# A change to a kernel

A Trainium2 kernel in raw Bass. Each change is traced through the code before it is run; then its result is given, and at the end why.

## The inputs

From the reference program:

~~~python
D_MODEL = 1024
BATCH = 1
SEQ = 1024
DEPTH = 1
DEC_BATCH = 8
DEC_SEQ = 1
PAST_LEN = 2048
PAGE_SIZE = 128
RW_HEADS = 8
RW_HEAD = 64
RW_WIDTH = RW_HEADS * RW_HEAD
DECAY_LORA = 64
AAA_LORA = 64
GATE_LORA = 128
RW_COLS = 3 * RW_WIDTH + DECAY_LORA + AAA_LORA + GATE_LORA
RW_GN_EPS = 1e-5 * RW_HEAD * RW_HEAD
DA_HEADS = 4
DA_QK = 64
DA_V = 2 * DA_QK
DA_QK_WIDTH = 2 * DA_HEADS * DA_QK
DA_V_WIDTH = DA_HEADS * DA_V
DA_COLS = 2 * DA_QK_WIDTH + DA_V_WIDTH
GATE_COLS = 2 * D_MODEL
IN_COLS = RW_COLS + DA_COLS + GATE_COLS
D_FF = 128 * ((8 * D_MODEL // 3 + 127) // 128)
ROPE_THETA = 10000.0
Q_BLOCK = 128
NORM_EPS = 1e-6
F32 = jnp.float32
kernel_name = "rwkv7_diffattn_macaron_hybrid_step"
~~~

The reference program's inputs, by name, type and shape:

~~~text
x_prompt: float32 [1, 1024, 1024]
x_sample: float32 [8, 1, 1024]
cache_k: float32 [1, 160, 128, 8, 64]
cache_v: float32 [1, 160, 128, 4, 128]
state_wkv: float32 [1, 8, 8, 64, 64]
state_shift: float32 [1, 8, 1792]
page_table: int32 [8, 16]
ffn1_norm: float32 [1, 1024]
ffn1_up: float32 [1, 1024, 5632]
ffn1_down: float32 [1, 2816, 1024]
mix_norm: float32 [1, 1024]
w_in: float32 [1, 1024, 5376]
gate_bias: float32 [1, 2048]
rw_mu: float32 [1, 1792]
rw_w0: float32 [1, 512]
rw_w2: float32 [1, 64, 512]
rw_a0: float32 [1, 512]
rw_a2: float32 [1, 64, 512]
rw_g2: float32 [1, 128, 512]
rw_k_k: float32 [1, 512]
rw_k_a: float32 [1, 512]
rw_r_k: float32 [1, 8, 64]
rw_ln_w: float32 [1, 512]
rw_ln_b: float32 [1, 512]
da_lq1: float32 [1, 64]
da_lk1: float32 [1, 64]
da_lq2: float32 [1, 64]
da_lk2: float32 [1, 64]
da_subln: float32 [1, 512]
w_proj_a: float32 [1, 512, 1024]
w_proj_b: float32 [1, 512, 1024]
w_out: float32 [1, 1024, 1024]
ffn2_norm: float32 [1, 1024]
ffn2_up: float32 [1, 1024, 5632]
ffn2_down: float32 [1, 2816, 1024]
final_norm: float32 [1024]
~~~

## The kernel

This version passes the check below. Parts that the changes do not touch are left out, as marked.

~~~python
import concourse.bass as bass
from concourse import mybir
from concourse.alu_op_type import AluOpType as ALU
from contextlib import ExitStack
import math
import numpy as np
F32 = mybir.dt.float32
F32R = mybir.dt.float32r
I32 = mybir.dt.int32
ACT = mybir.ActivationFunctionType
AX = mybir.AxisListType.X
ds = bass.ds
P = 128
D = 1024
KT = D // P
NP = 1024
NS = 8
NT = NP + NS
NCH = 3
CH = NT // NCH
# ... lines 21 to 23 left out
RW_COLS = 3 * RW + 256
ZT = RW_COLS // P
HP = 4
QT0, VT0, GT0 = ZT, ZT + 2 * HP, ZT + 3 * HP
GT = 2 * KT
C = 128
NC = NP // C
MID = C // 2
# ... lines 32 to 34 left out
EPS = 1e-6
GN_EPS = 1e-5 * 64 * 64
# ... lines 37 to 43 stand in the diff
ROW = {}
NROWS = 0
for _name, _n in PARAMS:
    ROW[_name] = NROWS
    NROWS += _n
# ... lines 49 to 57 stand in the diff
    CONST_AT[_name] = NCONST
    NCONST += _n
def shape_constants():
    table = np.zeros((P, NCONST), np.float32)
    r = np.arange(P)
    def put(name, a):
        table[:, CONST_AT[name]:CONST_AT[name] + a.shape[1]] = a
    put("ident", np.eye(P))
    put("ones", np.ones((P, P)))
    put("block_ones", (r[:, None] // 64 == r[None, :] // 64) * 1.0)
    put("top_ones", (r[:, None] < 64) * np.ones((P, P)))
    put("bottom_ones", (r[:, None] >= 64) * np.ones((P, P)))
# ... lines 70 to 78 stand in the diff
        half = 2 << l
        put(f"level{l}", ((s // (2 * half) == t // (2 * half)) & (s // half % 2 == 0) & (t // half % 2 == 1)) * 1.0)
# ... lines 81 to 99 left out
LINES = [
# ... lines 101 to 105 left out
    [("k_saved", 16 * HP), ("b_back", 16 * HP)], [("k_stored0", 16 * HP), ("kp_back", 16 * HP)],
# ... lines 107 to 136 stand in the diff
    "vector": ["w_split0", "w_split1", "psum_free0", "psum_free1"],
    "tensor": ["unit_done0", "unit_done1"],
}
class Events(dict):
# ... lines 141 to 153 left out
    def make(self, name):
        return self.ctx.enter_context(self.nc.semaphore("s_" + name))
# ... lines 156 to 158 left out
    def at(self, name, n):
        return self[name], n + self.base.get(name, 0)
def build(nc, A):
    ctx = ExitStack()
    with ctx:
        ev = Events(nc, ctx)
# ... lines 165 to 167 left out
        def at(name, cols, offset=None, dt=F32):
            if offset is None:
                offset = place[0]
                place[0] = (place[0] + cols * 4 + 31) // 32 * 32
            return nc.alloc_sbuf_tensor_at(name, [P, cols], dt, offset=offset)
# ... lines 173 to 177 left out
        def tiles(name, first, n, dt=F32):
# ... lines 179 to 194 left out
        span = at("mid_decay", HP * NC)[:, :].rearrange("p (h c) -> p h c", h=HP)
# ... lines 196 to 203 left out
        def K(name, n=None):
            width = n or dict(CONST_COLS)[name]
            first = CONST_AT[name]
            if first >= CONST_AT[LOOP_CONSTS]:
                first -= CONST_AT[LOOP_CONSTS]
                return masks[:, first:first + width]
            return const[:, first:first + width]
# ... lines 211 to 248 left out
        Rf, Kf, Vf = tiles("r_mix", 28, HP), tiles("k_new", 12, HP), tiles("v_mix", 36, HP)
        KKn = tiles("kk", 16, HP)
        Bf = tiles("b_vec", 20, HP)
        CUM = tiles("cum_y", 4, HP)
# ... lines 253 to 259 left out
        def work(n):
            for p in pools:
                if p[1] + n <= p[0].shape[1]:
# ... lines 263 to 279 stand in the diff
        dg = cols("row_diag", 8, 5 * 512).rearrange("p (v b j) -> p v b j", v=5, b=NS)
# ... lines 281 to 295 left out
        PS = ctx.enter_context(nc.psum_tensor("ps", [P, 8, 512], F32))
# ... lines 297 to 300 left out
        def ps4(bank, first=0, n=64):
            return PS[:, bank, first:first + HP * n].rearrange("p (h n) -> p h n", h=HP)
        def rows(name):
            src = A[name].rearrange("l h n -> l (h n)") if name == "rw_r_k" else A[name]
# ... lines 305 to 345 left out
        def bc(a, n):
# ... lines 347 to 352 stand in the diff
            return T[:, t % 2, 0:KT * n].rearrange("p (k n) -> p k n", k=KT)
        def settle(eng):
            if eng is nc.scalar:
                nc.scalar.activation(idle[:, 0:1], idle[:, 1:2], ACT.Copy)
            else:
                nc.gpsimd.tensor_tensor(idle[:, 2:3], idle[:, 1:2], idle[:, 1:2], ALU.add)
# ... lines 359 to 373 stand in the diff
        @block.sync
        def _(sp):
            def load_unit(s, c, src, nk=KT, second=None):
                sp.wait_ge(*ev.at(f"w_split{s}", c))
                h = HP
                sp.dma_start(stg[s][:, 0:h, :], src[:, 0:h]).then_inc(ev[f"w_loaded{s}"], 16)
# ... lines 380 to 456 left out
        def _(pool):
# ... lines 458 to 503 left out
                    nc.gpsimd.tensor_tensor(zm[:, 1:NP], z[:, 0:NP - 1], z[:, 1:NP], ALU.subtract).then_inc(ev["z_diff"], 1)
# ... lines 505 to 516 left out
                        nc.gpsimd.tensor_tensor(bh, bh, kkh, ALU.mult).then_inc(ev["b_made"], 1)
                        nc.gpsimd.tensor_tensor(kf[:, h, :], kf[:, h, :], fac, ALU.mult).then_inc(ev["kp_made"], 1)
# ... lines 519 to 534 left out
            pool.wait_ge(*ev.at("z_stored0", 16 * ring_before(ZT)))
            pool.wait_ge(*ev.at("z_stored1", 16 * ring_before(ZT + 1)))
            pool.wait_ge(*ev.at("z_rows_stored", 32))
            for dst, src, done in ((KKn, kk_save, "kk_back"), (Bf, b_save, "b_back"), (Kf, kp_save, "kp_back"),
# ... lines 539 to 574 stand in the diff
            pool.wait_ge(*ev.at("state_new", HP))
# ... lines 576 to 578 left out
            pool.wait_ge(*ev.at("ya_split", HP))
# ... lines 580 to 600 left out
        def _(act):
# ... lines 602 to 704 left out
            def side_move(i, k, kind, a, j):
                act.wait_ge(*ev.at("side_made", i + 1))
                src, third = PS[:, 6 + i % 2, :], slice(j * CH, (j + 1) * CH)
# ... lines 708 to 732 left out
                if kind == "back":
                    now = slice(3 * j * P, 3 * j * P + 3 * P if j < 2 else NT)
# ... lines 735 to 821 left out
            def decays(c):
                if c:
                    act.wait_ge(*ev.at("ck_rt", c))
                    act.wait_ge(*ev.at("cum_back1", 16))
                for h in range(HP):
                    last = sc.activation(Pb[:, h, :], CUMX[h][:, c, :], ACT.Exp, scale=LOGDECAY)
                last.then_inc(ev["ck_p"], 1)
                for h in range(HP):
                    last = sc.activation(Pinv[:, h, :], CUMX[h][:, c, 1:C + 1], ACT.Exp, scale=-LOGDECAY)
                last.then_inc(ev["ck_p"], 1)
# ... lines 832 to 858 stand in the diff
                act.wait_ge(*ev.at("y_var", h + 1))
                sc.activation(rstd, rstd, ACT.Sqrt).then_inc(ev["y_root"], 1)
                act.wait_ge(*ev.at("y_final", h + 1))
                sc.activation(YA[0][:, h, :], T[:, 0, :], ACT.Copy).then_inc(ev["ya_high"], 1)
# ... lines 863 to 888 left out
        def _(dve):
            ev.prime(dve, "vector")
            v = nc.vector
            def in_turn(instruction):
                dve.drain()
# ... lines 894 to 984 left out
            def rope(dst, u):
                s = u % 2
                for b in range(4):
                    src, to = slice(32 * b, 32 * b + 32), slice(32 * (b ^ 1), 32 * (b ^ 1) + 32)
# ... lines 989 to 1008 left out
                    in_turn(v.tensor_copy(vsam[:, h, :], T[:, s, NP:NT]).then_inc(ev["vsam_made"], 1))
# ... lines 1010 to 1019 left out
            def q_diag(b):
                if b:
                    dve.wait_ge(*ev.at("side_made", SIDE_AT["q", b - 1, 0]))
                in_turn(v.tensor_tensor(Qdg.rearrange("p (h n) -> p h n", h=HP), over_heads(K("ident")),
                                bc(qsam[:, :, b:b + 1], P), ALU.mult).then_inc(ev["q_diag"], 1))
# ... lines 1025 to 1033 left out
            def decay_sums(h):
                dve.wait_ge(*ev.at("side_moved", SIDE_AT["w", h, 2]))
                in_turn(v.tensor_copy(wsam[:, h, :], run[:, NP:NT]).then_inc(ev["wsam_made"], 1))
                for c in range(NC + 1):
                    now = run[:, max(0, c * C - MID):min(NP, c * C + MID)]
                    done = v.tensor_tensor_scan(now, K("ones", C if 0 < c < NC else MID), now, 0.0, ALU.mult, ALU.add)
# ... lines 1040 to 1060 left out
                in_turn(v.tensor_tensor(kkh, kkh, fac, ALU.mult).then_inc(ev["kk_made"], 1))
# ... lines 1062 to 1079 left out
                    in_turn(v.tensor_copy(zlast[:, :, m:m + 1], z[:, NP - 1:NT].unsqueeze(2)).then_inc(ev["z_last"], 1))
# ... lines 1081 to 1125 left out
                    in_turn(v.tensor_tensor(Wp, two[:, 0], two[:, 1], ALU.subtract).then_inc(ev["s_weights"], 1))
                    two = sexp.rearrange("p (n a) -> p a n", a=2)
                    in_turn(v.tensor_tensor(wself, two[:, 0], two[:, 1], ALU.subtract).then_inc(ev["s_weights"], 1))
# ... lines 1129 to 1141 left out
                in_turn(v.tensor_tensor(diag, diag, K("causal").unsqueeze(1).broadcast_to([P, 2, P]), ALU.add))
# ... lines 1143 to 1156 left out
                in_turn(v.scalar_tensor_tensor(p1, p1, inv[:, 0:1], p2, ALU.mult, ALU.subtract).then_inc(ev["w_ready"], 1))
                if qi >= 4:
                    dve.wait_ge(*ev.at("w_trans_hi", step + 1 - 4 * HP))
                    in_turn(v.tensor_copy(wT[s][:, 512:n], PS[:, 5, 0:n - 512]).then_inc(ev["w_hi_moved"], 1))
# ... lines 1161 to 1170 left out
            dve.wait_ge(*ev.at("o_sums", 1))
            in_turn(v.tensor_scalar(ch3(rmix[0:HP]), dense[0][0:HP], 1.0 / P, EPS, ALU.mult, ALU.add).then_inc(ev["o_mean"], 1))
# ... lines 1173 to 1211 stand in the diff
            dve.wait_ge(*ev.at("w_sample", 1))
            for h in range(HP):
                for n, vec in enumerate((KKn[:, h, NP:NT], wsam[:, h, :], Bf[:, h, NP:NT], Kf[:, h, NP:NT], Rf[:, h, NP:NT])):
                    in_turn(v.tensor_tensor(dg[:, n], K("ident_stack").unsqueeze(1).broadcast_to([P, NS, 64]),
                                    vec.unsqueeze(2).broadcast_to([P, NS, 64]), ALU.mult).then_inc(ev["row_diag"], 1))
# ... lines 1217 to 1233 left out
                in_turn(v.scalar_tensor_tensor(ch3(t0), dense[0], -1.0 / 64, ch3(y), ALU.mult, ALU.add).then_inc(ev["y_centred"], 1))
                dve.wait_ge(*ev.at("y_sq_sum", h + 1))
                in_turn(v.tensor_scalar(ch3(rstd), dense[1], 1.0 / 64, GN_EPS, ALU.mult, ALU.add).then_inc(ev["y_var"], 1))
# ... lines 1237 to 1245 left out
                in_turn(v.tensor_tensor(ch3(t0), ch3(t0), dense[1], ALU.mult).then_inc(ev["y_final"], 1))
                dve.wait_ge(*ev.at("ya_high", h + 1))
                in_turn(v.tensor_tensor(YA[1][:, h, :], t0, YA[0][:, h, :].bitcast(F32), ALU.subtract).then_inc(ev["ya_split"], 1))
# ... lines 1249 to 1268 left out
                    in_turn(v.tensor_tensor(ch3(T[:, 0, :]), ch3(ga), dense[0], ALU.mult).then_inc(ev["merge_a_free"], 1))
# ... lines 1270 to 1272 left out
                    in_turn(v.tensor_tensor(T[:, 0, :], T[:, 0, :], T[:, 1, :], ALU.add).then_inc(ev["merge_full"], 1))
# ... lines 1274 to 1302 left out
        def _(pe):
            ev.prime(pe, "tensor")
            mm = nc.tensor.matmul
# ... lines 1306 to 1361 left out
            nc.tensor.transpose(PS[:, 5, 0:NROWS], prow[0:NROWS, :], K("ident")[0:NROWS, 0:NROWS])
            nc.tensor.transpose(PS[:, 5, P:P + NS * ZT], srow[0:NS * ZT, :], K("ident")[0:NS * ZT, 0:NS * ZT])\
# ... lines 1364 to 1447 left out
                        last = nc.tensor.transpose(out[0:NS, h * P:(h + 1) * P], (vsam if a else ksam)[:, h, :], K("ident"))
# ... lines 1449 to 1457 left out
                    last = nc.tensor.transpose(out[0:9 * ZT, 0:P], flat(zlast), K("ident"))
# ... lines 1459 to 1554 left out
            for h in range(HP):
                pe.wait_ge(*ev.at("o_sq", h + 1))
                for j in range(NCH):
                    last = mm(dense[0][0:HP, j], osel[:, HP * h:HP * h + HP], osq[:, h, j * CH:(j + 1) * CH],
                              start=(h == 0), stop=(h == HP - 1))
# ... lines 1560 to 1656 stand in the diff
            last.then_inc(ev["wkv_trans"], 1)
            pe.wait_ge(*ev.at("ck_y_out", NC))
            pe.wait_ge(*ev.at("wkv_made", 1))
            for h in range(HP):
                pe.wait_ge(*ev.at("row_diag", 5 * h + 5))
# ... lines 1662 to 1718 left out
                    last = nc.tensor.transpose(PSf[0:n, b + k * P:b + (k + 1) * P], X[:, k, t * P:t * P + n], K("ident"))
# ... lines 1720 to 1730 left out
def kernel(**inputs):
# ... lines 1732 to 1737 left out
    for name in _INS:
        a = _np.ascontiguousarray(inputs[name])
        arrays["in_" + name] = a
        A[name] = nc.dram_tensor("in_" + name, a.shape, _mybir.dt.from_np(a.dtype), kind="ExternalInput").ap()
    for name, a in zip(("const_table", "const_rotary", "const_fresh"), shape_constants()):
        arrays[name] = _np.ascontiguousarray(a)
        A[name] = nc.dram_tensor(name, a.shape, F32, kind="ExternalInput").ap()
    for name, shape in _OUTS:
        A[name] = nc.dram_tensor("out_" + name, shape, F32, kind="ExternalOutput").ap()
# ... lines 1747 to 1749 left out
~~~

## The check

Each version is built for the chip and then run in the instruction-level simulator with its race detector on. The run must end, and the outputs must be finite and agree with the reference within bounds. A version can fail by a data race, a semaphore race, a deadlock, NaN or inf, wrong values, a read of memory that it has not written, or a refusal by the build. The simulator fills memory that was never written with NaN and refuses most reads of bytes that still belong to an earlier tile.

## Change 1, to the kernel above

~~~diff
--- before.py
+++ after.py
@@ -37,7 +37,7 @@
 LAM_INIT = 0.8 - 0.6 * math.exp(0.0)
 SCALE = 64 ** -0.5
 LOGDECAY = -math.exp(-0.5)
-LEVELS = 6
+LEVELS = 5
 PARAMS = [("ffn1_norm", 8), ("mix_norm", 8), ("ffn2_norm", 8), ("final_norm", 8), ("gate_bias", 16),
           ("rw_mu", ZT), ("rw_w0", 4), ("rw_a0", 4), ("rw_k_k", 4), ("rw_k_a", 4), ("rw_r_k", 4),
           ("rw_ln_w", 4), ("rw_ln_b", 4), ("da_subln", 4)]
@@ -49,9 +49,9 @@
 ROW["lambda"] = NROWS
 NROWS += 2
 CONST_COLS = [("ident", 128), ("ones", 128), ("block_ones", 128), ("top_ones", 128), ("bottom_ones", 128),
-              ("causal", 128), ("ident_stack", 64), ("strict_neg", 128), ("strict", 128), ("incl", 128),
-              ("pair_ts_neg", 128), ("pair_st", 128)] + [(f"level{l}", 128) for l in range(LEVELS)]
-LOOP_CONSTS = "strict_neg"
+              ("causal", 128), ("ident_stack", 64), ("strict", 128), ("incl", 128), ("strict_neg", 64),
+              ("pair_ts_neg", 64), ("pair_st", 64)] + [(f"level{l}", 64) for l in range(LEVELS)]
+LOOP_CONSTS = "strict"
 CONST_AT = {}
 NCONST = 0
 for _name, _n in CONST_COLS:
@@ -70,9 +70,10 @@
     put("causal", np.where(r[None, :] <= r[:, None], 0.0, -1e30))
     put("ident_stack", (r[:, None] % 64 == np.arange(64)[None, :]) * 1.0)
     s, t = r[:, None], r[None, :]
-    put("strict_neg", (s < t) * -1.0)
     put("strict", (s < t) * 1.0)
     put("incl", (s <= t) * 1.0)
+    s, t = s % 64, t[:, :64]
+    put("strict_neg", (s < t) * -1.0)
     put("pair_ts_neg", ((s // 2 == t // 2) & (s > t)) * -1.0)
     put("pair_st", ((s // 2 == t // 2) & (s < t)) * 1.0)
     for l in range(LEVELS):
@@ -107,30 +108,30 @@
     [("k_stored1", 16 * HP), ("r_back", 16 * HP)], [("row_stored", 32), ("v_back", 16 * HP)],
     [("pages_loaded", 16), ("masks_loaded", 16), ("x_back", 32)], [("z_rows_stored", 32), ("wkv_stored", 16)],
     [("state_stored", 16 * NS)],
-    [("x_moved0", 9), ("kv_moved0", 8), ("probs_made", 64), ("ck_t1_moved", 96), ("y_sq", HP)],
+    [("x_moved0", 9), ("kv_moved0", 8), ("probs_made", 64), ("ck_t1_moved", NC * LEVELS), ("y_sq", HP)],
     [("x_moved1", 9), ("kv_moved1", 8), ("w_lo_moved", 32), ("ck_p", 16), ("y_root", HP)],
     [("x_high", 9), ("side_moved", NSIDE), ("o_moved", 32), ("ck_tok_moved", 24), ("ya_high", HP)],
-    [("x_squared", 9), ("lam_exp", 1), ("z_act", 2), ("s_exp", 2), ("osum_moved", NS), ("ck_r_moved0", NC), ("yb_high", HP)],
-    [("rstd_moved", 3), ("kk_scaled", HP), ("o_sq", HP), ("ck_u_moved0", NC), ("merge_high", KT)],
-    [("kk_sq", HP), ("ck_y_out", NC), ("y_moved1", 4)], [("o_root", 1)],
+    [("x_squared", 9), ("lam_exp", 1), ("z_act", 2), ("s_exp", 2), ("osum_moved", NS), ("ck_r_moved", NC), ("yb_high", HP)],
+    [("rstd_moved", 3), ("kk_scaled", HP), ("o_sq", HP), ("ck_u_moved", 2 * NC), ("merge_high", KT)],
+    [("kk_sq", HP), ("ck_y_out", NC), ("y_moved1", 4)], [("o_root", 1), ("ck_lo_moved", NC)],
     [("tok_clear", 1), ("par_moved", 2), ("lam_prod", 1), ("x_scaled", 9), ("rope_done", 8), ("z_place", ZT), ("neg_max", 32),
-     ("ck_lt", 16), ("row_diag", 5 * HP), ("yb_full", HP), ("merge_full", KT), ("y_moved0", 5)],
-    [("x_low", 9), ("vsam_made", HP), ("z_last", ZT), ("w_ready", 32), ("ck_l_read", 16), ("state_new", HP), ("yb_split", HP),
+     ("ck_lt", NC), ("row_diag", 5 * HP), ("yb_full", HP), ("merge_full", KT), ("y_moved0", 5)],
+    [("x_low", 9), ("vsam_made", HP), ("z_last", ZT), ("w_ready", 32), ("ck_aka", NC), ("state_new", HP), ("yb_split", HP),
      ("merged", KT)],
     [("ksam_made", 1), ("s_self_prod", 1), ("s_max_part", 1), ("s_shifted", 2), ("s_sum_part", 1),
-     ("s_weights", 2), ("o_sample", NS), ("o_mean", 1), ("ck_x", 16), ("wkv_made", 1), ("y_centred", HP)],
-    [("q_diag", NS), ("w_hi_moved", 16), ("ck_ak", 16), ("y_var", HP)],
-    [("wsam_made", HP), ("ck_arb", 16), ("bonus_prod", HP)], [("run_made", HP), ("ck_x_level", 80), ("y_final", HP)],
-    [("kk_made", HP), ("ck_y_level", 96), ("ya_split", HP), ("merge_a_free", KT)], [("z_mixed", ZT), ("ck_r_moved1", NC)],
-    [("norm_inverse", HP), ("ck_u_moved1", NC)],
-    [("x_trans", 18), ("kv_trans", 16), ("scores_done", 32), ("ck_gram", 24), ("rows_made", HP), ("o_spread", HP), ("y_trans", 9)],
+     ("s_weights", 2), ("o_sample", NS), ("o_mean", 1), ("ck_x", NC), ("wkv_made", 1), ("y_centred", HP)],
+    [("q_diag", NS), ("w_hi_moved", 16), ("ck_akr", NC), ("y_var", HP)],
+    [("wsam_made", HP), ("ck_arb", NC), ("bonus_prod", HP)], [("run_made", HP), ("ck_x_level", NC * (LEVELS - 1)), ("y_final", HP)],
+    [("kk_made", HP), ("ck_y_level", NC * LEVELS), ("ya_split", HP), ("merge_a_free", KT)], [("z_mixed", ZT), ("ck_r_full", NC)],
+    [("norm_inverse", HP), ("ck_s", NC + 1)],
+    [("x_trans", 18), ("kv_trans", 16), ("scores_done", 32), ("ck_blocks", 2 * NC), ("rows_made", HP), ("o_spread", HP), ("y_trans", 9)],
     [("par_trans", 1), ("rstd_rows", 2), ("lam_sums", 1), ("s_sum", 1),
-     ("o_sums", 1), ("wkv_trans", 1), ("y_sum", HP), ("tok_summed", 1)],
+     ("o_sums", 1), ("ck_dy", NC * LEVELS), ("wkv_trans", 1), ("y_sum", HP), ("tok_summed", 1)],
     [("side_made", NSIDE), ("w_trans_lo", 32), ("ck_tok", 24), ("y_sq_sum", HP)],
-    [("w_trans_hi", 16), ("ck_t1", 96), ("bonus_sum", HP)],
-    [("o_done", 32), ("ck_d", 96), ("g_made", HP), ("merge_a", KT)],
-    [("value_used", 32), ("ck_r", 16)], [("osum_trans", NS), ("ck_u", 16)],
-    [("z_diff", ZT), ("ck_mask", 96)], [("b_made", HP), ("ck_at", NC)], [("kp_made", HP), ("ck_bt", NC)],
+    [("w_trans_hi", 16), ("ck_t1", NC * LEVELS), ("bonus_sum", HP)],
+    [("o_done", 32), ("ck_dx", NC * (LEVELS - 1)), ("g_made", HP), ("merge_a", KT)],
+    [("value_used", 32), ("ck_r", NC)], [("osum_trans", NS), ("ck_u", 16)],
+    [("z_diff", ZT), ("ck_mask", NC * LEVELS)], [("b_made", HP), ("ck_at", NC)], [("kp_made", HP), ("ck_bt", NC)],
     [("s_max_all", 1), ("ck_kt", NC)],
 ]
 PRIMED = {
@@ -263,17 +264,18 @@
                     p[1] += n
                     return p[0][:, p[1] - n:p[1]]
             assert False, "the chunk loop's buffers are full"
-        def per_head(n, count):
-            return [work(HP * n).rearrange("p (h n) -> p h n", h=HP) for _ in range(count)]
-        LTs, btm, Xs, Ys, T1s, arbs = [per_head(C, 2) for _ in range(6)]
-        akx = [work(HP * 2 * C).rearrange("p (h a t) -> p h a t", h=HP, a=2) for _ in range(2)]
+        def per_head(n):
+            return work(HP * n).rearrange("p (h n) -> p h n", h=HP)
+        def both_heads(n):
+            return work(2 * HP * n).rearrange("p (x h n) -> p x h n", x=2, h=HP)
         ar = [work(HP * 2 * C).rearrange("p (h a t) -> p h a t", h=HP, a=2) for _ in range(2)]
-        bts, kts = [per_head(C, 2) for _ in range(2)]
-        vtok, ktok, btok = per_head(C, 3)
-        Pinv, = per_head(C, 1)
-        Pb, = per_head(C + 1, 1)
-        Rs, Us = [work(2 * HP * 64).rearrange("p (x h j) -> p x h j", x=2, h=HP) for _ in range(2)]
-        Ss = per_head(64, 2)
+        aka, akr, arb = [both_heads(C) for _ in range(3)]
+        Xs, Ys, btm = [[both_heads(64) for _ in range(2)] for _ in range(3)]
+        bts, kts = [[per_head(C) for _ in range(2)] for _ in range(2)]
+        LT, LO, T1s, Rs, Us = [both_heads(64) for _ in range(5)]
+        vtok, ktok, btok, Pinv = [per_head(C) for _ in range(4)]
+        Ss = [per_head(64) for _ in range(2)]
+        Pb = per_head(C + 1)
         cumx = cum.rearrange("p (c n) -> p c n", c=NC)
         CUMX = [CUM[:, h, :].rearrange("p (c n) -> p c n", c=NC) for h in range(HP)]
         St = at("state", 2 * KT * P, base)[:, :].rearrange("p (h b j) -> p h b j", h=HP, b=NS)
@@ -347,6 +349,10 @@
             return a.broadcast_to([a.shape[0], a.shape[1], n])
         def over_heads(a):
             return a.unsqueeze(1).broadcast_to([a.shape[0], HP, a.shape[1]])
+        def over_blocks(a):
+            return a.unsqueeze(1).broadcast_to([a.shape[0], 2 * HP, a.shape[1]])
+        def heads8(a):
+            return a.rearrange("p x h n -> p (x h) n")
         halves = (slice(0, 64), slice(64, 128))
         def turned(t):
             n = P if t < 8 else NS
@@ -359,15 +365,14 @@
             eng.drain()
         STEPS = 8 * HP
         FILL_STEP = [s for s in range(HP, STEPS) for _ in range(2 if s >= STEPS - HP else 1)]
-        def level(c, l, x):
-            return c * (2 * LEVELS) + (2 * l + x + 1)
-        L_PS, ABA_PS, ABR_PS = [[ps4(b + x, 0, C) for x in range(2)] for b in (0, 2, 0)]
-        AK_PS = [PS[:, 4 + 2 * x:6 + 2 * x, :].rearrange("p b (h n) -> p (b h) n", h=2) for x in range(2)]
-        T1_PS, DX_PS, DY_PS = [[ps4(b + x, 0, C) for x in range(2)] for b in (2, 4, 0)]
-        TOK_PS = [ps4(6, 0, C), ps4(7, 0, C), ps4(6, 0, C)]
-        R_PS, U_PS = [[ps4(b + x) for x in range(2)] for b in (6, 2)]
-        DS_PS = ps4(4)
-        Y_PS = [ps4(5, 0, C), ps4(0, 0, C)]
+        def level(c, l):
+            return c * LEVELS + l + 1
+        def by_head(bank):
+            return PS[:, bank, :].rearrange("p (x h n) -> p x h n", x=2, h=HP)
+        T1_PS, DX_PS, DY_PS, R_PS, U_PS, L_PS, ABA_PS, LO_PS = [by_head(b) for b in (0, 1, 2, 3, 4, 5, 6, 7)]
+        AKA_PS, AKR_PS, ABR_PS = [PS[:, b:b + 2, :].rearrange("p x (h n) -> p x h n", h=HP) for b in (5, 3, 5)]
+        TOK_PS = [ps4(7, 0, C), ps4(7, 0, C), ps4(3, 0, C)]
+        DS_PS, Y_PS = ps4(3), ps4(4, 0, C)
         VIEW_SC = SC.rearrange("p (b g m) -> p b g m", b=NS, g=PAGES)
         VIEW_W = Wp.rearrange("p (b g h) -> p b g h", b=NS, g=PAGES)
         block = ctx.enter_context(nc.Block())
@@ -539,36 +544,55 @@
                                    (Rf, r_save, "r_back"), (Vf, v_save, "v_back")):
                 for h in range(HP):
                     pool.dma_start(dst[:, h, :], src[h]).then_inc(ev[done], 16)
-            def products(c):
-                now = slice(c * C, (c + 1) * C)
+            def now(c):
+                return slice(c * C, (c + 1) * C)
+            def gram_sides(c):
                 pool.wait_ge(*ev.at("ck_p", 2 * c + 2))
                 if c >= 2:
+                    pool.wait_ge(*ev.at("ck_r", c - 1))
+                nc.gpsimd.tensor_tensor(ar[c % 2][:, :, 0, :], KKn[:, :, now(c)], Pb[:, :, 0:C], ALU.mult).then_inc(ev["ck_at"], 1)
+                nc.gpsimd.tensor_tensor(bts[c % 2], Bf[:, :, now(c)], Pinv, ALU.mult).then_inc(ev["ck_bt"], 1)
+            def keys(c):
+                nc.gpsimd.tensor_tensor(kts[c % 2], Kf[:, :, now(c)], Pinv, ALU.mult).then_inc(ev["ck_kt"], 1)
+            def queries(c):
+                if c >= 2:
                     pool.wait_ge(*ev.at("ck_y", c - 1))
-                nc.gpsimd.tensor_tensor(ar[c % 2][:, :, 0, :], KKn[:, :, now], Pb[:, :, 0:C], ALU.mult).then_inc(ev["ck_at"], 1)
-                nc.gpsimd.tensor_tensor(bts[c % 2], Bf[:, :, now], Pinv, ALU.mult).then_inc(ev["ck_bt"], 1)
-                nc.gpsimd.tensor_tensor(kts[c % 2], Kf[:, :, now], Pinv, ALU.mult).then_inc(ev["ck_kt"], 1)
-                nc.gpsimd.tensor_tensor(ar[c % 2][:, :, 1, :], Rf[:, :, now], Pb[:, :, 1:C + 1], ALU.mult).then_inc(ev["ck_rt"], 1)
+                nc.gpsimd.tensor_tensor(ar[c % 2][:, :, 1, :], Rf[:, :, now(c)], Pb[:, :, 1:C + 1], ALU.mult).then_inc(ev["ck_rt"], 1)
+            def mask(c, l):
+                n = c * LEVELS + l
+                if n >= 2:
+                    pool.wait_ge(*ev.at("ck_t1", n - 1))
+                nc.gpsimd.tensor_tensor(heads8(btm[n % 2]), heads8(LT), over_blocks(K(f"level{l}")), ALU.mult)\
+                    .then_inc(ev["ck_mask"], 1)
+            def first_masks(c):
+                pool.wait_ge(*ev.at("ck_lt", c + 1))
+                mask(c, 0)
+                if c >= 2:
+                    pool.wait_ge(*ev.at("ck_u", 2 * c - 2))
+                y = heads8(Ys[c % 2])
+                nc.gpsimd.tensor_tensor(y, heads8(LT), over_blocks(K("pair_st")), ALU.mult).then_inc(ev["ck_y_pair"], 1)
+                pool.wait_ge(*ev.at("ck_y_pair", c + 1))
+                nc.gpsimd.tensor_tensor(y, y, over_blocks(K("ident_stack")), ALU.add).then_inc(ev["ck_y_first"], 1)
+                mask(c, 1)
             for done in ("kk_back", "b_back", "kp_back", "r_back"):
                 pool.wait_ge(*ev.at(done, 16 * HP))
             pool.wait_ge(*ev.at("masks_loaded", 16))
             pool.wait_ge(*ev.at("o_sums", 1))
-            products(0)
+            gram_sides(0)
+            keys(0)
+            queries(0)
+            first_masks(0)
             for c in range(NC):
-                for l in range(LEVELS):
-                    for x in range(2):
-                        if l == 0:
-                            pool.wait_ge(*ev.at("ck_lt", 2 * c + x + 1))
-                        else:
-                            pool.wait_ge(*ev.at("ck_t1", level(c, l - 1, x)))
-                        nc.gpsimd.tensor_tensor(btm[x], LTs[x], over_heads(K(f"level{l}")), ALU.mult).then_inc(ev["ck_mask"], 1)
-                    if l == 0:
-                        for x in range(2):
-                            nc.gpsimd.tensor_tensor(Ys[x], LTs[x], over_heads(K("pair_st")), ALU.mult).then_inc(ev["ck_y_pair"], 1)
-                        for x in range(2):
-                            pool.wait_ge(*ev.at("ck_y_pair", 2 * c + x + 1))
-                            nc.gpsimd.tensor_tensor(Ys[x], Ys[x], over_heads(K("ident")), ALU.add).then_inc(ev["ck_y_first"], 1)
-                    if l == 2 and c + 1 < NC:
-                        products(c + 1)
+                if c + 1 < NC:
+                    gram_sides(c + 1)
+                mask(c, 2)
+                if c + 1 < NC:
+                    keys(c + 1)
+                mask(c, 3)
+                mask(c, 4)
+                if c + 1 < NC:
+                    queries(c + 1)
+                    first_masks(c + 1)
             pool.wait_ge(*ev.at("wkv_made", 1))
             pool.dma_start(A["wkv_prompt"][0, 0].rearrange("(h two) i j -> i h two j", two=2),
                            wfin[0:64].rearrange("i h (two j) -> i h two j", two=2)).then_inc(ev["wkv_stored"], 16)
@@ -832,27 +856,42 @@
             def move(c, k, dst):
                 act.wait_ge(*ev.at("ck_tok", 3 * c + k + 1))
                 sc.activation(dst, TOK_PS[k], ACT.Copy).then_inc(ev["ck_tok_moved"], 1)
+            def t1_move(c, l):
+                act.wait_ge(*ev.at("ck_t1", level(c, l)))
+                sc.activation(heads8(T1s), heads8(T1_PS), ACT.Copy).then_inc(ev["ck_t1_moved"], 1)
+            def solution(p, half):
+                act.wait_ge(*ev.at("ck_u", 2 * p + half + 1))
+                q = halves[half]
+                sc.activation(heads8(Us)[q], heads8(U_PS)[q], ACT.Copy, scale=-1.0).then_inc(ev["ck_u_moved"], 1)
             decays(0)
-            for c in range(NC):
-                move(c, 0, vtok)
-                for l in range(LEVELS):
-                    for x in range(2):
-                        act.wait_ge(*ev.at("ck_t1", level(c, l, x)))
-                        sc.activation(T1s[x], T1_PS[x], ACT.Copy).then_inc(ev["ck_t1_moved"], 1)
-                    if l == 0:
-                        move(c, 1, ktok)
-                    if l == 1:
-                        move(c, 2, btok)
-                        if c + 1 < NC:
-                            decays(c + 1)
-                act.wait_ge(*ev.at("ck_r", 2 * c + 1))
-                sc.activation(Rs[:, 0], R_PS[0], ACT.Copy).then_inc(ev["ck_r_moved0"], 1)
-                act.wait_ge(*ev.at("ck_u", 2 * c + 1))
-                sc.activation(Us[:, 0], U_PS[0], ACT.Copy, scale=-1.0).then_inc(ev["ck_u_moved0"], 1)
-                act.wait_ge(*ev.at("ck_y", c + 1))
-                for x in range(2):
-                    last = sc.activation(CUM[halves[x], :, c * C:(c + 1) * C], Y_PS[x][halves[x]], ACT.Copy)
-                last.then_inc(ev["ck_y_out"], 1)
+            decays(1)
+            for c in range(NC + 1):
+                p = c - 1
+                if c < NC:
+                    t1_move(c, 0)
+                if c:
+                    act.wait_ge(*ev.at("ck_r", p + 1))
+                    sc.activation(heads8(Rs), heads8(R_PS), ACT.Copy).then_inc(ev["ck_r_moved"], 1)
+                    solution(p, 0)
+                if c < NC:
+                    t1_move(c, 1)
+                    act.wait_ge(*ev.at("ck_lo", c + 1))
+                    sc.activation(heads8(LO)[halves[0]], heads8(LO_PS)[halves[0]], ACT.Copy).then_inc(ev["ck_lo_moved"], 1)
+                if c:
+                    solution(p, 1)
+                if c < NC:
+                    t1_move(c, 2)
+                if c:
+                    act.wait_ge(*ev.at("ck_y", p + 1))
+                    sc.activation(CUM[:, :, p * C:(p + 1) * C], Y_PS, ACT.Copy).then_inc(ev["ck_y_out"], 1)
+                if c < NC:
+                    t1_move(c, 3)
+                    move(c, 0, vtok)
+                    t1_move(c, 4)
+                    move(c, 1, ktok)
+                    move(c, 2, btok)
+                if c + 2 < NC:
+                    decays(c + 2)
             for h in range(HP):
                 act.wait_ge(*ev.at("y_centred", h + 1))
                 sc.activation(T[:, 1, :], T[:, 0, :], ACT.Square).then_inc(ev["y_sq"], 1)
@@ -1173,39 +1212,59 @@
             in_turn(v.memset(Ss[0], 0.0).then_inc(ev["ck_s"], 1))
             dve.wait_ge(*ev.at("ck_span", 1))
             dve.wait_ge(*ev.at("masks_loaded", 16))
-            eye = over_heads(K("ident"))
-            both = K("strict", 2 * C).rearrange("p (a t) -> p a t", a=2).unsqueeze(1).broadcast_to([P, HP, 2, C])
-            for c in range(NC):
-                dve.wait_ge(*ev.at("ck_gram", 3 * c + 1))
-                for x in range(2):
-                    in_turn(v.tensor_tensor(LTs[x], ABA_PS[x], over_heads(K("strict_neg")), ALU.mult).then_inc(ev["ck_lt"], 1))
-                for x in range(2):
-                    in_turn(v.tensor_tensor(Xs[x], L_PS[x], over_heads(K("pair_ts_neg")), ALU.mult).then_inc(ev["ck_l_read"], 1))
-                    in_turn(v.tensor_tensor(Xs[x], Xs[x], eye, ALU.add).then_inc(ev["ck_x"], 1))
-                dve.wait_ge(*ev.at("ck_gram", 3 * c + 2))
-                for x in range(2):
-                    in_turn(v.tensor_tensor(akx[x], AK_PS[x].rearrange("p h (a t) -> p h a t", a=2), both, ALU.mult)
-                            .then_inc(ev["ck_ak"], 1))
-                dve.wait_ge(*ev.at("ck_gram", 3 * c + 3))
-                for x in range(2):
-                    in_turn(v.tensor_tensor(arbs[x], ABR_PS[x], over_heads(K("incl")), ALU.mult).then_inc(ev["ck_arb"], 1))
-                for l in range(LEVELS):
-                    for x in range(2):
-                        dve.wait_ge(*ev.at("ck_d", level(c, l, x)))
-                        if l < LEVELS - 1:
-                            in_turn(v.tensor_tensor(Xs[x], Xs[x], DX_PS[x], ALU.add).then_inc(ev["ck_x_level"], 1))
-                        in_turn(v.tensor_tensor(Ys[x], Ys[x], DY_PS[x], ALU.add).then_inc(ev["ck_y_level"], 1))
-                dve.wait_ge(*ev.at("ck_r", 2 * c + 2))
-                in_turn(v.tensor_copy(Rs[:, 1], R_PS[1]).then_inc(ev["ck_r_moved1"], 1))
-                dve.wait_ge(*ev.at("ck_u", 2 * c + 2))
-                in_turn(v.tensor_scalar(Us[:, 1], U_PS[1], -1.0, None, ALU.mult).then_inc(ev["ck_u_moved1"], 1))
-                dve.wait_ge(*ev.at("ck_ds", c + 1))
-                new = Ss[(c + 1) % 2]
-                in_turn(v.tensor_tensor(new, Ss[c % 2], DS_PS, ALU.add))
-                in_turn(v.tensor_tensor(new, new, bc(span[:, :, c:c + 1], 64), ALU.mult).then_inc(ev["ck_s"], 1))
-                if c == 0:
+            def wide(name):
+                return K(name).unsqueeze(1).broadcast_to([P, 2 * HP, C])
+            def blocks(c):
+                x = heads8(Xs[c % 2])
+                dve.wait_ge(*ev.at("ck_blocks", 2 * c + 1))
+                if c:
+                    dve.wait_ge(*ev.at("ck_mask", level(c - 1, LEVELS - 1)))
+                in_turn(v.tensor_tensor(heads8(LT), heads8(ABA_PS), over_blocks(K("strict_neg")), ALU.mult).then_inc(ev["ck_lt"], 1))
+                dve.wait_ge(*ev.at("ck_blocks", 2 * c + 2))
+                in_turn(v.tensor_tensor(x, heads8(L_PS), over_blocks(K("pair_ts_neg")), ALU.mult))
+                in_turn(v.tensor_tensor(x, x, over_blocks(K("ident_stack")), ALU.add).then_inc(ev["ck_x"], 1))
+            def level_sums(c, l):
+                x, y = heads8(Xs[c % 2]), heads8(Ys[c % 2])
+                if l < LEVELS - 1:
+                    dve.wait_ge(*ev.at("ck_dx", c * (LEVELS - 1) + l + 1))
+                    in_turn(v.tensor_tensor(x, x, heads8(DX_PS), ALU.add).then_inc(ev["ck_x_level"], 1))
+                dve.wait_ge(*ev.at("ck_dy", level(c, l)))
+                in_turn(v.tensor_tensor(y, y, heads8(DY_PS), ALU.add).then_inc(ev["ck_y_level"], 1))
+            def full_side(p):
+                q = halves[1]
+                dve.wait_ge(*ev.at("ck_lu", p + 1))
+                in_turn(v.tensor_tensor(heads8(Rs)[q], heads8(Rs)[q], heads8(R_PS)[q], ALU.add).then_inc(ev["ck_r_full"], 1))
+            def next_state(p):
+                new = Ss[(p + 1) % 2]
+                dve.wait_ge(*ev.at("ck_ds", p + 1))
+                in_turn(v.tensor_tensor(new, Ss[p % 2], DS_PS, ALU.add))
+                in_turn(v.tensor_tensor(new, new, bc(span[:, :, p:p + 1], 64), ALU.mult).then_inc(ev["ck_s"], 1))
+            blocks(0)
+            for c in range(NC + 1):
+                p = c - 1
+                if c < NC:
+                    level_sums(c, 0)
+                    dve.wait_ge(*ev.at("ck_aka_made", c + 1))
+                    in_turn(v.tensor_tensor(heads8(aka), heads8(AKA_PS), wide("strict"), ALU.mult).then_inc(ev["ck_aka"], 1))
+                if c:
+                    full_side(p)
+                if c < NC:
+                    level_sums(c, 1)
+                    level_sums(c, 2)
+                if c:
+                    next_state(p)
+                else:
                     dve.wait_ge(*ev.at("o_root", 1))
                     in_turn(v.reciprocal(rmix[0:HP], rmix[0:HP]).then_inc(ev["o_rstd"], 1))
+                if c < NC:
+                    level_sums(c, 3)
+                    if c + 1 < NC:
+                        blocks(c + 1)
+                    dve.wait_ge(*ev.at("ck_akr_made", c + 1))
+                    in_turn(v.tensor_tensor(heads8(akr), heads8(AKR_PS), wide("incl"), ALU.mult).then_inc(ev["ck_akr"], 1))
+                    level_sums(c, 4)
+                    dve.wait_ge(*ev.at("ck_abr_made", c + 1))
+                    in_turn(v.tensor_tensor(heads8(arb), heads8(ABR_PS), wide("incl"), ALU.mult).then_inc(ev["ck_arb"], 1))
             dve.wait_ge(*ev.at("wkv_trans", 1))
             in_turn(v.tensor_copy(wfin[0:64], ps4(6, 0, P)[0:64]).then_inc(ev["wkv_made"], 1))
             dve.wait_ge(*ev.at("state_loaded", 16 * NS))
@@ -1560,97 +1619,173 @@
             last.then_inc(ev["o_sums"], 1)
             pe.wait_ge(*ev.at("o_mean", 1))
             pe.wait_ge(*ev.at("v_back", 16 * HP))
-            for c in range(NC):
+            SQUARES = [(0, 0), (1, 1), (0, 1), (1, 0)]
+            def blocks(c):
+                art, bt = ar[c % 2], bts[c % 2]
+                pe.wait_ge(*ev.at("ck_at", c + 1))
+                pe.wait_ge(*ev.at("ck_bt", c + 1))
+                if c:
+                    pe.wait_ge(*ev.at("ck_aka", c))
+                for h in range(HP):
+                    for x, t in SQUARES:
+                        q, s = halves[x], halves[t]
+                        last = mm(ABA_PS[s, x, h], bt[q, h, s], art[q, h, 0, s], start=True, stop=True)
+                last.then_inc(ev["ck_blocks"], 1)
+                for h in range(HP):
+                    for x, t in SQUARES:
+                        q, s = halves[x], halves[t]
+                        last = mm(L_PS[s, x, h], art[q, h, 0, s], bt[q, h, s], start=True, stop=True)
+                last.then_inc(ev["ck_blocks"], 1)
+            def lower_products(c, l):
+                m, x = btm[(c * LEVELS + l) % 2], Xs[c % 2]
+                pe.wait_ge(*ev.at("ck_mask", level(c, l)))
+                if l == 0:
+                    pe.wait_ge(*ev.at("ck_x", c + 1))
+                else:
+                    pe.wait_ge(*ev.at("ck_x_level", c * (LEVELS - 1) + l))
+                for a in range(2):
+                    for h in range(HP):
+                        for q in halves:
+                            last = mm(T1_PS[q, a, h], m[q, a, h], x[q, a, h], start=True, stop=True)
+                last.then_inc(ev["ck_t1"], 1)
+            def level_products(c, l):
+                y = Ys[c % 2]
+                pe.wait_ge(*ev.at("ck_t1_moved", level(c, l)))
+                if l == 0:
+                    pe.wait_ge(*ev.at("ck_y_first", c + 1))
+                if level(c, l) > 1:
+                    pe.wait_ge(*ev.at("ck_y_level", level(c, l) - 1))
+                if l < LEVELS - 1:
+                    for a in range(2):
+                        for h in range(HP):
+                            for q in halves:
+                                last = mm(DX_PS[q, a, h], y[q, a, h], T1s[q, a, h], start=True, stop=True)
+                    last.then_inc(ev["ck_dx"], 1)
+                for a in range(2):
+                    for h in range(HP):
+                        for q in halves:
+                            last = mm(DY_PS[q, a, h], T1s[q, a, h], y[q, a, h], start=True, stop=True)
+                last.then_inc(ev["ck_dy"], 1)
+            def grams(out, left, right, done):
+                for h in range(HP):
+                    for x, q in enumerate(halves):
+                        last = mm(out[:, x, h], left[q, h, :], right[q, h, :], start=True, stop=True)
+                last.then_inc(ev[done], 1)
+            def turn(c, k, src):
+                for h in range(HP):
+                    last = nc.tensor.transpose(TOK_PS[k][:, h], src[:, h], K("ident"))
+                last.then_inc(ev["ck_tok"], 1)
+            def right_side(p):
+                art, old = ar[p % 2], Ss[p % 2]
+                pe.wait_ge(*ev.at("ck_tok_moved", 3 * p + 3))
+                pe.wait_ge(*ev.at("ck_aka", p + 1))
+                pe.wait_ge(*ev.at("ck_s", p + 1))
+                for h in range(HP):
+                    for x, q in enumerate(halves):
+                        mm(R_PS[:, x, h], art[q, h, 0, :], old[q, h, :], start=(h == 0 and x == 0), stop=False)
+                for x in range(2):
+                    for h in range(HP):
+                        last = mm(R_PS[:, x, h], aka[:, x, h], vtok[:, h, halves[x]], start=False, stop=(h == HP - 1 and x == 1))
+                last.then_inc(ev["ck_r"], 1)
+            def solve(p, q):
+                y = Ys[p % 2]
+                for x in range(2):
+                    for h in range(HP):
+                        last = mm(U_PS[q, x, h], y[q, x, h], Rs[q, x, h], start=True, stop=True)
+                last.then_inc(ev["ck_u"], 1)
+            def state_change(p):
+                pe.wait_ge(*ev.at("ck_u_moved", 2 * p + 2))
+                for x, q in enumerate(halves):
+                    for h in range(HP):
+                        mm(DS_PS[q, h], ktok[:, h, q], vtok[:, h, q], start=True, stop=False)
+                        last = mm(DS_PS[q, h], btok[:, h, q], Us[:, x, h], start=False, stop=True)
+                last.then_inc(ev["ck_ds"], 1)
+            def outputs(p):
+                art, old = ar[p % 2], Ss[p % 2]
+                pe.wait_ge(*ev.at("ck_akr", p + 1))
+                pe.wait_ge(*ev.at("ck_arb", p + 1))
+                for h in range(HP):
+                    for x, q in enumerate(halves):
+                        mm(Y_PS[q, h], old[q, h, :], art[q, h, 1, :], start=(h == 0), stop=False)
+                for h in range(HP):
+                    for x, q in enumerate(halves):
+                        mm(Y_PS[q, h], vtok[:, h, q], akr[:, x, h], start=False, stop=False)
+                for h in range(HP):
+                    for x, q in enumerate(halves):
+                        last = mm(Y_PS[q, h], Us[:, x, h], arb[:, x, h], start=False, stop=(h == HP - 1))
+                last.then_inc(ev["ck_y"], 1)
+            blocks(0)
+            for c in range(NC + 1):
+                p, run_level = c - 1, c < NC
                 art, bt, kt = ar[c % 2], bts[c % 2], kts[c % 2]
-                now = slice(c * C, (c + 1) * C)
+                if run_level:
+                    lower_products(c, 0)
+                if c:
+                    right_side(p)
+                if run_level:
+                    level_products(c, 0)
+                if c:
+                    pe.wait_ge(*ev.at("ck_r_moved", p + 1))
+                    pe.wait_ge(*ev.at("ck_y_level", level(p, LEVELS - 1)))
+                    pe.wait_ge(*ev.at("ck_akr", p + 1))
+                    solve(p, halves[0])
+                if run_level:
+                    pe.wait_ge(*ev.at("ck_kt", c + 1))
+                    if c:
+                        pe.wait_ge(*ev.at("ck_arb", c))
+                    else:
+                        pe.wait_ge(*ev.at("ck_lt", 1))
+                    grams(AKA_PS, kt, art[:, :, 0, :], "ck_aka_made")
+                    lower_products(c, 1)
+                if c:
+                    pe.wait_ge(*ev.at("ck_u_moved", 2 * p + 1))
+                    pe.wait_ge(*ev.at("ck_lo_moved", p + 1))
+                    for x in range(2):
+                        for h in range(HP):
+                            last = mm(R_PS[halves[1], x, h], LO[halves[0], x, h], Us[halves[0], x, h], start=True, stop=True)
+                    last.then_inc(ev["ck_lu"], 1)
+                if run_level:
+                    if c:
+                        pe.wait_ge(*ev.at("ck_tok_moved", 3 * c))
+                    for h in range(HP):
+                        for x, q in enumerate(halves):
+                            last = mm(LO_PS[halves[0], x, h], bt[q, h, halves[0]], art[q, h, 0, halves[1]], start=True, stop=True)
+                    last.then_inc(ev["ck_lo"], 1)
+                    level_products(c, 1)
+                if c:
+                    pe.wait_ge(*ev.at("ck_r_full", p + 1))
+                    solve(p, halves[1])
+                if run_level:
+                    lower_products(c, 2)
+                if c:
+                    state_change(p)
+                if run_level:
+                    level_products(c, 2)
+                if c:
+                    outputs(p)
+                if not run_level:
+                    break
+                lower_products(c, 3)
+                if c + 1 < NC:
+                    blocks(c + 1)
+                level_products(c, 3)
+                pe.wait_ge(*ev.at("ck_lo_moved", c + 1))
+                turn(c, 0, Vf[:, :, c * C:(c + 1) * C])
+                pe.wait_ge(*ev.at("ck_rt", c + 1))
+                pe.wait_ge(*ev.at("ck_s", c + 1))
                 if c:
                     pe.wait_ge(*ev.at("ck_y_out", c))
-                pe.wait_ge(*ev.at("ck_at", c + 1))
-                pe.wait_ge(*ev.at("ck_bt", c + 1))
-                for h in range(HP):
-                    for x, q in enumerate(halves):
-                        mm(L_PS[x][:, h], art[q, h, 0, :], bt[q, h, :], start=True, stop=True)
-                for h in range(HP):
-                    for x, q in enumerate(halves):
-                        last = mm(ABA_PS[x][:, h], bt[q, h, :], art[q, h, 0, :], start=True, stop=True)
-                last.then_inc(ev["ck_gram"], 1)
-                pe.wait_ge(*ev.at("ck_kt", c + 1))
-                pe.wait_ge(*ev.at("ck_rt", c + 1))
-                pe.wait_ge(*ev.at("ck_s", c + 1))
-                for h in range(HP):
-                    for x, q in enumerate(halves):
-                        last = mm(AK_PS[x][:, h], kt[q, h, :], art[q, h].rearrange("p a t -> p (a t)"), start=True, stop=True)
-                last.then_inc(ev["ck_gram"], 1)
-                pe.wait_ge(*ev.at("ck_l_read", 2 * c + 2))
-                for h in range(HP):
-                    for x, q in enumerate(halves):
-                        last = mm(ABR_PS[x][:, h], bt[q, h, :], art[q, h, 1, :], start=True, stop=True)
-                last.then_inc(ev["ck_gram"], 1)
-                def turn(k, src):
-                    for h in range(HP):
-                        last = nc.tensor.transpose(TOK_PS[k][:, h], src[:, h], K("ident"))
-                    last.then_inc(ev["ck_tok"], 1)
-                pe.wait_ge(*ev.at("ck_ak", 2 * c + 2))
-                turn(0, Vf[:, :, now])
-                for l in range(LEVELS):
-                    for x in range(2):
-                        pe.wait_ge(*ev.at("ck_mask", level(c, l, x)))
-                        if l == 0:
-                            pe.wait_ge(*ev.at("ck_x", 2 * c + x + 1))
-                        else:
-                            pe.wait_ge(*ev.at("ck_x_level", c * (2 * LEVELS - 2) + 2 * (l - 1) + x + 1))
-                        for h in range(HP):
-                            last = mm(T1_PS[x][:, h], btm[x][:, h], Xs[x][:, h], start=True, stop=True)
-                        last.then_inc(ev["ck_t1"], 1)
-                    if l == 0:
-                        turn(1, kt)
-                    if l == 1:
-                        pe.wait_ge(*ev.at("ck_tok_moved", 3 * c + 1))
-                        turn(2, bt)
-                    for x in range(2):
-                        pe.wait_ge(*ev.at("ck_t1_moved", level(c, l, x)))
-                        if l == 0:
-                            pe.wait_ge(*ev.at("ck_y_first", 2 * c + x + 1))
-                            pe.wait_ge(*ev.at("ck_arb", 2 * c + x + 1))
-                        else:
-                            pe.wait_ge(*ev.at("ck_y_level", level(c, l - 1, x)))
-                        if l < LEVELS - 1:
-                            for h in range(HP):
-                                mm(DX_PS[x][:, h], Ys[x][:, h], T1s[x][:, h], start=True, stop=True)
-                        for h in range(HP):
-                            last = mm(DY_PS[x][:, h], T1s[x][:, h], Ys[x][:, h], start=True, stop=True)
-                        last.then_inc(ev["ck_d"], 1)
-                old = Ss[c % 2]
-                pe.wait_ge(*ev.at("ck_tok_moved", 3 * c + 3))
-                for h in range(HP):
-                    for x, q in enumerate(halves):
-                        mm(R_PS[x][:, h], art[q, h, 0, :], old[q, h, :], start=(h == 0), stop=False)
-                for x in range(2):
-                    for h in range(HP):
-                        last = mm(R_PS[x][:, h], akx[x][:, h, 0, :], vtok[:, h, x * 64:(x + 1) * 64], start=False, stop=(h == HP - 1))
-                    last.then_inc(ev["ck_r"], 1)
-                for x in range(2):
-                    pe.wait_ge(*ev.at("ck_y_level", level(c, LEVELS - 1, x)))
-                    pe.wait_ge(*ev.at(f"ck_r_moved{x}", c + 1))
-                    for h in range(HP):
-                        last = mm(U_PS[x][:, h], Ys[x][:, h], Rs[:, x, h, :], start=True, stop=True)
-                    last.then_inc(ev["ck_u"], 1)
-                for x, q in enumerate(halves):
-                    pe.wait_ge(*ev.at(f"ck_u_moved{x}", c + 1))
-                    for h in range(HP):
-                        mm(DS_PS[q, h], ktok[:, h, q], vtok[:, h, q], start=True, stop=False)
-                        last = mm(DS_PS[q, h], btok[:, h, q], Us[:, x, h, :], start=False, stop=True)
-                last.then_inc(ev["ck_ds"], 1)
-                for h in range(HP):
-                    for x, q in enumerate(halves):
-                        mm(Y_PS[x][q, h], old[q, h, :], art[q, h, 1, :], start=(h == 0), stop=False)
-                for h in range(HP):
-                    for x, q in enumerate(halves):
-                        mm(Y_PS[x][q, h], vtok[:, h, q], akx[x][:, h, 1, :], start=False, stop=False)
-                for h in range(HP):
-                    for x, q in enumerate(halves):
-                        last = mm(Y_PS[x][q, h], Us[:, x, h, :], arbs[x][:, h], start=False, stop=(h == HP - 1))
-                last.then_inc(ev["ck_y"], 1)
+                grams(AKR_PS, kt, art[:, :, 1, :], "ck_akr_made")
+                lower_products(c, 4)
+                pe.wait_ge(*ev.at("ck_tok_moved", 3 * c + 1))
+                turn(c, 1, kt)
+                level_products(c, 4)
+                pe.wait_ge(*ev.at("ck_akr", c + 1))
+                turn(c, 2, bt)
+                if c + 1 < NC:
+                    pe.wait_ge(*ev.at("ck_x", c + 2))
+                    pe.wait_ge(*ev.at("ck_lt", c + 2))
+                grams(ABR_PS, bt, art[:, :, 1, :], "ck_abr_made")
             pe.wait_ge(*ev.at("ck_s", NC + 1))
             for h in range(HP):
                 last = nc.tensor.transpose(ps4(6, 0, P)[0:64, h], Ss[NC % 2][:, h], K("ident"))
~~~

### Trace

1. Hunks in order.
- `LEVELS` 6→5; `strict_neg`, `pair_*`, `level*` become 64 wide, rows taken mod 64; `LOOP_CONSTS = "strict"`.
- `LINES`: `ck_*` names and totals regrouped; `ck_s` joins `norm_inverse`.
- Buffers: `both_heads` tiles [p, x, h, n]; `aka, akr, arb, LO` new; `Xs, Ys, btm` double.
- `over_blocks`, `heads8`.
- PSUM map: T1 0, DX 1, DY 2, R 3, U 4, L 5, ABA 6, LO 7; AKA 5-6, AKR 3-4, ABR 5-6; TOK 7, 7, 3; DS 3; Y 4.
- Pool, ACT, DVE and PE chunk loops rewritten as a pipeline, p = c-1.

2. Constants. `strict` and `incl` are put before `s, t = s % 64, t[:, :64]`, so they stay 128 wide for `wide`. Levels have half = 2..32, which covers a 64 block. All loop masks lie at or after `strict`, inside `masks`.

3. Totals. Per chunk: `ck_blocks` 2, `ck_t1`/`ck_dy`/`ck_mask`/`ck_y_level`/`ck_t1_moved` 5, `ck_dx`/`ck_x_level` 4, `ck_tok` 3, `ck_u`/`ck_u_moved` 2. `ck_p`: decays 0..7 give 16. `ck_s`: memset plus 8 gives 9. All match `LINES`, each with one incrementing engine. `ck_lo`, `ck_lu`, `ck_aka_made` are not in `LINES`; their making is in the left-out `Events` lines.

4. Space in floats per partition. Old: 6144+2048+2048+2048+1536+512+516+1024+512 = 16388. New: 2048+3072+3072+2048+2560+2048+512+516 = 15876. Smaller; the pools are left out.

5. Progress, c = 0 to 1. PE `lower_products(0,1)` needs `ck_mask` 2 (from `first_masks(0)`) and `ck_x_level` 1. Pool `gram_sides(1)` needs `ck_p` 4, given by `decays(1)`, which needs `ck_rt` 1 from `queries(0)`. `mask(0,2)` needs `ck_t1` 1, `mask(0,4)` `ck_t1` 3. DVE `blocks(1)` needs `ck_mask` 5 and PE `blocks(1)`, which needs `ck_at` 2 and `ck_aka` 1, both earlier. PE's `ck_x` 2 wait before ABR is met by DVE `blocks(1)`, placed ahead of the `ck_akr_made` wait. `decays(2)` waits `ck_rt` 2 from `queries(1)`. At c = 8, `ck_r` 8, `ck_u` 16, `ck_s` 9 and `ck_y_out` 8 are reached. No cycle appears.

6. Bank reuse across engines.
- Bank 0: `lower_products(c,l+1)` follows `level_products(c,l)`, which waited `ck_t1_moved`.
- Banks 1, 2: `ck_y_level` at `level-1` covers both DVE reads.
- Bank 3: `right_side` waits `ck_tok_moved` 3p+3; the `ck_lu` write follows `ck_r_moved`; DS follows `ck_r_full`. AKR(c) overwrites DS(p), read by `next_state(p)`, whose increment makes `ck_s` = p+2 = c+1, the value waited. `turn(c,2)` waits `ck_akr`.
- Bank 4: `solve` waits `ck_akr` p+1; `outputs` follows the `ck_u_moved` 2p+2 wait; AKR waits `ck_y_out` c.
- Banks 5, 6: AKA waits `ck_arb` c. At c = 0 it waits only `ck_lt` 1; does the `L_PS` read remain open? `lower_products(0,0)` waited `ck_x` 1 earlier on PE, which closes it. `blocks(c+1)` waits `ck_aka` c+1; ABR waits `ck_x`, `ck_lt` c+2.
- Bank 7: LO waits `ck_tok_moved` 3c, `turn(c,0)` waits `ck_lo_moved`, `turn(c,1)` waits 3c+1.

7. SBUF reuse. `aka(c)` overwrites what `right_side(p)` reads; `ck_aka_made` comes from a later matmul, and matmuls complete in program order. `LO(c)` copy waits `ck_lo`, issued after the `ck_lu` matmuls. `vtok`, `akr`, `arb` writes wait on PE increments after `outputs(p)`. `Ys[c%2]` waits `ck_u` 2c-2, the last solve of chunk c-2. `Pb`/`Pinv` rewrite waits `ck_rt`, the last Pool reader. `LT` waits `ck_mask` of the last level.

8. PE row tiles sharing a bank. Before the change, `x` chose the bank: `R_PS[x]` used banks 6 and 7, `L_PS[x]` 0 and 1. Now `by_head` puts x = 0 in columns 0-255 and x = 1 in columns 256-511 of one bank. The operand `q = halves[x]` has 64 rows starting at partition 0 or 64, so each x is a different row tile. The Trainium skill, "PSUM — Partial Sum Buffer", states that different row tiles may not access one bank at the same time, that software must synchronise them, and that two such writes of one tiling mode into one bank × quadrant raise the collision. Row tiles overlap in the array, so completion order does not separate them.

9. `blocks(0)`, the first matmuls. With `SQUARES`, h = 0: (0,0) rows 0-63 into partitions 0-63; (1,1) rows 64-127 into 64-127; (0,1) rows 0-63 into 64-127; (1,0) rows 64-127 into 0-63; then h = 1 (0,0) rows 0-63 into 0-63. The second and third matmuls are adjacent, come from different row tiles, and both write bank 6, quadrants 2-3. The fourth and fifth do the same on quadrants 0-1. No wait or drain stands between them. `L_PS` repeats this in bank 5.

10. The same pattern elsewhere. In `right_side`, `mm(R_PS[:, x, h], art[q, h, 0, :], old[q, h, :], ...)` alternates x with 128 output partitions, so both row tiles write bank 3 on all quadrants back to back. `LO_PS[halves[0], x, h]` alternates row tiles into bank 7, partitions 0-63. `grams` keeps x in separate banks; T1, DX, DY and Y first-group matmuls pair row tile q with partitions q, which keeps their quadrants disjoint. The `ck_lu` group uses one row tile.

11. Written-bits. R: one `start` at h = 0, x = 0 over all quadrants; later columns overwrite, then accumulate. Y: `start=(h == 0)` fires once per half, on separate quadrants. DS: each pair finishes before the next start clears the bits, and data stay. `LO` is written on partitions 0-63 and read only there.

12. Weighing. Counts, progress, cross-engine bank hand-offs and written-bits close on printed waits. What stays open is the unsynchronised writing of one PSUM bank × quadrant from two row tiles, present on every schedule from `blocks(0)` in bank 6, and again in banks 5, 3 and 7. The forecast is a PSUM bank conflict, reported as a data race; a refusal at build on the same rule ranks second, and a pass needs the detector to ignore this rule.

Verdict before the run: it fails with a data race (chance of passing: 22 in 100).

### Result

The version failed with a data race.

~~~text
PsumBankConflict: PSUM bank conflict (core 0): PE WRITE(ps) and the earlier PE WRITE(ps) both use PSUM bank 6, partitions 64-95, and nothing orders them: the earlier instruction is PE instruction #8638 and engine PE is only synchronized with PE instructions through #8636. PSUM collision: two Tensor Engine matmuls from different row tiles (stationary operands at SBUF partitions 64 and 0, tiling mode 64x64) write the same PSUM bank quadrant (partitions 64-127 and 64-127) without ordering. The PE array runs different row tiles of one tiling mode concurrently; on trn2 this is NRT error 1004 (PSUM_COLLISION) at 4 or more fp32 columns per matmul and silently wrong sums at 1-2 columns.
Prior Instruction I-15556 :  PE Matmult out=[dt.float32@ps_set+265472:[[4096, 64], [1, 64]]] in=[dt.float32@chunk_work_117_set+264256:[[4128, 64], [1, 64]], dt.float32@chunk_work3_119_set+262208:[[4096, 64], [1, 64]]] start_tensor_calc=True stop_tensor_calc=True tile_size=(64, 64) tile_position=(64, 64) 
Current Instruction I-15557 :  PE Matmult out=[dt.float32@ps_set+265216:[[4096, 64], [1, 64]]] in=[dt.float32@chunk_work_117_set+64:[[4128, 64], [1, 64]], dt.float32@chunk_work3_119_set+64:[[4096, 64], [1, 64]]] start_tensor_calc=True stop_tensor_calc=True tile_size=(64, 64) tile_position=(0, 64) 
~~~

## Why change 1 failed

Another version passed the same check. Against the failing version (the hunks that bear on the fault; 7 others are left out):

~~~diff
--- before.py
+++ after.py
@@ -369,7 +371,10 @@
             return c * LEVELS + l + 1
         def by_head(bank):
             return PS[:, bank, :].rearrange("p (x h n) -> p x h n", x=2, h=HP)
-        T1_PS, DX_PS, DY_PS, R_PS, U_PS, L_PS, ABA_PS, LO_PS = [by_head(b) for b in (0, 1, 2, 3, 4, 5, 6, 7)]
+        def two_banks(bank, first):
+            return PS[:, bank:bank + 2, first:first + HP * 64].rearrange("p x (h n) -> p x h n", h=HP)
+        T1_PS, DX_PS, DY_PS, U_PS = [by_head(b) for b in (0, 1, 2, 7)]
+        R_PS, LO_PS, L_PS, ABA_PS = [two_banks(b, n) for b, n in ((3, 0), (3, 256), (5, 0), (5, 256))]
         AKA_PS, AKR_PS, ABR_PS = [PS[:, b:b + 2, :].rearrange("p x (h n) -> p x h n", h=HP) for b in (5, 3, 5)]
         TOK_PS = [ps4(7, 0, C), ps4(7, 0, C), ps4(3, 0, C)]
         DS_PS, Y_PS = ps4(3), ps4(4, 0, C)
@@ -1216,12 +1221,11 @@
                 return K(name).unsqueeze(1).broadcast_to([P, 2 * HP, C])
             def blocks(c):
                 x = heads8(Xs[c % 2])
-                dve.wait_ge(*ev.at("ck_blocks", 2 * c + 1))
+                dve.wait_ge(*ev.at("ck_blocks", c + 1))
                 if c:
                     dve.wait_ge(*ev.at("ck_mask", level(c - 1, LEVELS - 1)))
-                in_turn(v.tensor_tensor(heads8(LT), heads8(ABA_PS), over_blocks(K("strict_neg")), ALU.mult).then_inc(ev["ck_lt"], 1))
-                dve.wait_ge(*ev.at("ck_blocks", 2 * c + 2))
-                in_turn(v.tensor_tensor(x, heads8(L_PS), over_blocks(K("pair_ts_neg")), ALU.mult))
+                in_turn(v.tensor_tensor(LT, ABA_PS, over_both(K("strict_neg")), ALU.mult).then_inc(ev["ck_lt"], 1))
+                in_turn(v.tensor_tensor(Xs[c % 2], L_PS, over_both(K("pair_ts_neg")), ALU.mult))
                 in_turn(v.tensor_tensor(x, x, over_blocks(K("ident_stack")), ALU.add).then_inc(ev["ck_x"], 1))
             def level_sums(c, l):
                 x, y = heads8(Xs[c % 2]), heads8(Ys[c % 2])
@@ -1629,8 +1633,7 @@
                 for h in range(HP):
                     for x, t in SQUARES:
                         q, s = halves[x], halves[t]
-                        last = mm(ABA_PS[s, x, h], bt[q, h, s], art[q, h, 0, s], start=True, stop=True)
-                last.then_inc(ev["ck_blocks"], 1)
+                        mm(ABA_PS[s, x, h], bt[q, h, s], art[q, h, 0, s], start=True, stop=True)
                 for h in range(HP):
                     for x, t in SQUARES:
                         q, s = halves[x], halves[t]
@@ -1682,10 +1685,10 @@
                 pe.wait_ge(*ev.at("ck_s", p + 1))
                 for h in range(HP):
                     for x, q in enumerate(halves):
-                        mm(R_PS[:, x, h], art[q, h, 0, :], old[q, h, :], start=(h == 0 and x == 0), stop=False)
+                        mm(R_PS[:, x, h], art[q, h, 0, :], old[q, h, :], start=(h == 0), stop=False)
                 for x in range(2):
                     for h in range(HP):
-                        last = mm(R_PS[:, x, h], aka[:, x, h], vtok[:, h, halves[x]], start=False, stop=(h == HP - 1 and x == 1))
+                        last = mm(R_PS[:, x, h], aka[:, x, h], vtok[:, h, halves[x]], start=False, stop=(h == HP - 1))
                 last.then_inc(ev["ck_r"], 1)
             def solve(p, q):
                 y = Ys[p % 2]
~~~

`by_head` places both values of `x` in one bank, so `ABA_PS` is bank 6 for both row tiles. In `blocks(0)`, `SQUARES` issues (1,1) and then (0,1) through `mm(ABA_PS[s, x, h], bt[q, h, s], art[q, h, 0, s], ...)`. These are I-15556 and I-15557: 265472 − 64·4096 = 3328 = 6·512 + 256, and 265216 − 262144 = 3072 = 6·512. Both write partitions 64-127, from tile positions (64, 64) and (0, 64), with no wait between them.

The message and the Trainium skill, "PSUM — Partial Sum Buffer", give the same rule: row tiles of one tiling mode run concurrently and must not write one bank × quadrant unordered. The earlier kernel chose the bank by `x` (`ABA_PS[x]` in banks 2 and 3).

The repair's `two_banks` restores that: x = 0 writes bank 5 and x = 1 bank 6. This is a cure. `L_PS` and `ABA_PS` now share those banks, so `ck_blocks` rises once, after both groups. The same fault in `L_PS`, `R_PS` and `LO_PS` is gone too, as all three use `two_banks`, and `R_PS` takes `start=(h == 0)` once per bank.

At 64 fp32 columns per matmul, a chip would raise error 1004 by both sources (not run).

The trace in hindsight. Step 9 decided it, on the rule set out in step 8: it named the second and third matmuls of `blocks(0)`, bank 6, quadrants 2-3, which is the pair I-15556 and I-15557. The result settles that the build accepts the pattern and that the detector applies the row-tile rule. The further conflicts named in steps 9 and 10, in banks 5, 3 and 7, were not reached by the run; the passing version removes them. Step 3 rested on the left-out `Events` lines for `ck_lo`, `ck_lu` and `ck_aka_made`, and step 4 on the left-out pool sizes.

To carry over. When a change packs the outputs of 64-row matmuls into fewer PSUM banks, list row tile, bank and quadrant for each matmul of a run with no wait in it. Different row tiles of one tiling mode need different banks, disjoint quadrants, or a wait or an explicit drain between them.
